# Two transformer-style blocks with mixers, a dense layer and mixture-of-experts layers

A Trainium2 kernel in Tile, and a series of changes to it. Each change is traced through the code, then its result is given.

The kernel keeps 256 tokens of width 1024 in one SBUF tile `x` and updates it through `mixer1`, `moe1` and a two-layer `Block2`. Most weights of `Block2` stream from HBM through the `raw` and `spl` pools, are split into high and low parts, and are multiplied on `nc.tensor` by `mm3` as three products accumulated in PSUM. The PSUM tiles that `K.ps()` gives in `Block2` come from a tag `ps` with eight buffers, each a [P, 512] fp32 tile, and are read out by `nc.scalar` or `nc.vector`. In `Block2.moe` a software-pipelined loop of 57 steps walks 8 experts of 7 slices, carrying `todo` from one step to the next and the sums of an expert in `accs`; a conditional block then handles counts above `cap`. Tile derives the waits from the reads and writes of each tile and gives out slots per tag in the order of first writes.

## The inputs

The reference program's inputs, by name, type and shape:

~~~text
x: float32 [1, 256, 1024]
positions: int32 [1, 256]
g_mix: float32 [1, 1024]
w_in: float32 [1, 1024, 2208]
g_cq: float32 [1, 256]
w_uq: float32 [1, 256, 8, 96]
g_ckv: float32 [1, 128]
w_uk: float32 [1, 128, 8, 64]
w_uv: float32 [1, 128, 8, 64]
g_qn: float32 [1, 96]
g_kn: float32 [1, 96]
g_mla_out: float32 [1, 512]
rw_mu: float32 [1, 1792]
rw_w0: float32 [1, 512]
rw_w2: float32 [1, 64, 512]
rw_a0: float32 [1, 512]
rw_a2: float32 [1, 64, 512]
rw_g2: float32 [1, 128, 512]
rw_k_k: float32 [1, 512]
rw_k_a: float32 [1, 512]
rw_r_k: float32 [1, 8, 64]
rw_lnx_g: float32 [1, 512]
rw_lnx_b: float32 [1, 512]
w_o: float32 [1, 1024, 1024]
g_ffn: float32 [1, 1024]
w_group: float32 [1, 1024, 4]
b_group: float32 [1, 4]
w_expert: float32 [1, 1024, 32]
b_expert: float32 [1, 32]
w_gate: float32 [1, 32, 1024, 256]
w_up: float32 [1, 32, 1024, 256]
w_down: float32 [1, 32, 256, 1024]
p_2: float32 [2, 1, 256, 256]
w_in_2: float32 [2, 1024, 1536]
pool_w_2: float32 [2, 4, 128, 128]
pool_scale_2: float32 [2, 512]
conv_w_2: float32 [2, 31, 512]
conv_b_2: float32 [2, 512]
conv_ln_g_2: float32 [2, 512]
conv_ln_b_2: float32 [2, 512]
conv_pw_2: float32 [2, 512, 512]
w_out_2: float32 [2, 1024, 1024]
ln1_g_2: float32 [2, 1024]
ln1_b_2: float32 [2, 1024]
dense_w1_2: float32 [1, 1024, 2816]
dense_w3_2: float32 [1, 1024, 2816]
dense_w2_2: float32 [1, 2816, 1024]
router_w_2: float32 [1, 1024, 8]
exp_w1_2: float32 [1, 8, 1024, 3584]
exp_w3_2: float32 [1, 8, 1024, 3584]
exp_w2_2: float32 [1, 8, 3584, 1024]
ln2_g_2: float32 [2, 1024]
ln2_b_2: float32 [2, 1024]
ple_gate_w_2: float32 [2, 1024, 1024]
ple_w_2: float32 [2, 256, 1024]
~~~

## The kernel

This version passes the check below. Parts that the changes do not touch are left out, as marked.

~~~python
import math
from contextlib import ExitStack
import concourse.bass as bass
import concourse.tile as tile
from concourse import mybir
from concourse.masks import make_identity
F32 = mybir.dt.float32
F32R = mybir.dt.float32r
I32 = mybir.dt.int32
U32 = mybir.dt.uint32
AF = mybir.ActivationFunctionType
ALU = mybir.AluOpType
AX = mybir.AxisListType
PSUM = bass.MemoryType.PSUM
ADD, SUB, MUL = ALU.add, ALU.subtract, ALU.mult
MAX, MIN, EQ = ALU.max, ALU.min, ALU.is_equal
P = 128
D = 1024
KC = D // P
NT = 2
TOK = 256
NEG = -1.0e30
INV_FREQ = [10000.0 ** (-i / 16.0) for i in range(16)]
# ... lines 24 to 26 left out
TWO_PI_INV = 1.0 / (2.0 * math.pi)
class Kern:
    def __init__(self, nc, tc, ctx):
        self.nc, self.tc, self.ctx = nc, tc, ctx
        self.n = 0
        self.const = ctx.enter_context(tc.tile_pool(name="const", bufs=1))
    def nm(self, s):
        self.n += 1
        return f"{s}_{self.n}"
    def psum(self, ctx, bufs=8, name="ps"):
        return ctx.enter_context(self.tc.tile_pool(name=name, bufs=bufs, space=PSUM))
    def ps(self, pool=None):
        return (pool or self.ps_pool).tile([P, 512], F32, tag="ps", name=self.nm("ps"))
    def t(self, pool, shape, dt=F32, tag=None, bufs=None):
        n = self.nm(tag or "t")
        if tag is None:
            tag = n
        kw = {} if bufs is None else {"bufs": bufs}
        return pool.tile(list(shape), dt, tag=tag, name=n, **kw)
    def c(self, shape, dt=F32):
        return self.t(self.const, shape, dt)
    def base_consts(self):
        nc = self.nc
        self.one = self.c([P, 1])
        nc.vector.memset(self.one, 1.0)
        self.ident = self.c([P, P])
        make_identity(nc, self.ident)
        self.ones = self.c([P, P])
        nc.gpsimd.memset(self.ones, 1.0)
        self.upper = self.c([P, P])
        nc.gpsimd.memset(self.upper, 1.0)
        nc.gpsimd.affine_select(out=self.upper, in_=self.upper, pattern=[[1, P]], compare_op=ALU.is_gt,
                                fill=0.0, base=0, channel_multiplier=-1)
    def stream_pools(self, ctx, raw=6, split=3, side="left"):
        tc = self.tc
        self.raw = ctx.enter_context(tc.tile_pool(name="raw", bufs=raw, reuse_waits="tile", side=side))
        self.spl = ctx.enter_context(tc.tile_pool(name="spl", bufs=split, reuse_waits="tile", side=side))
    def load(self, src, kc, n):
        r = self.t(self.raw, [P, kc, n], F32, tag="raw")
        self.nc.sync.dma_start(r, src.rearrange("(k p) n -> p k n", p=P))
        return r
# ... lines 68 to 80 left out
    def mm3(self, out, a, b, first, last):
        mm = self.nc.tensor.matmul
        mm(out, a[0], b[0], start=first, stop=False)
        mm(out, a[0], b[1], start=False, stop=False)
        mm(out, a[1], b[0], start=False, stop=last)
    def warm(self, func, after=None):
        src = self.one if after is None else after
        o = self.c([P, 1])
        self.nc.scalar.activation(o, src, func, scale=0.0, bias=self.one)
# ... lines 90 to 112 left out
    def rstd(self, pool, ss, n, eps, shape=None):
        nc = self.nc
        v = self.t(pool, list(ss.shape), F32, tag="rstd", bufs=4)
        nc.vector.tensor_scalar(v, ss, 1.0 / n, eps, op0=MUL, op1=ADD)
        nc.vector.reciprocal(v, v)
        nc.scalar.activation(v, v, AF.Sqrt)
        return v
    def transpose_rows(self, rows, hi, lo, col=None, bias=None, full=None):
        nc = self.nc
        for c in range(KC):
# ... lines 123 to 133 left out
def mixer1(K, a, x, late, beside):
    nc, tc = K.nc, K.tc
    with ExitStack() as ctx:
        def open_pool(name, bufs=1, side="left"):
            cx = ctx.enter_context(ExitStack())
            p_ = cx.enter_context(tc.tile_pool(name=name, bufs=bufs, reuse_waits="tile", side=side))
            return cx, p_
# ... lines 141 to 144 left out
        tmpA = ctxA.enter_context(tc.tile_pool(name="m1At", bufs=2, reuse_waits="tile"))
        K.stream_pools(ctxA, 4, 3)
        K.ps_pool = K.psum(ctxA)
        T = lambda shape, dt=F32: K.t(pool, shape, dt)
        L = lambda shape, dt=F32: K.t(poolL, shape, dt)
        A = lambda shape, dt=F32: K.t(poolA, shape, dt)
        W = lambda shape, tag, dt=F32, bufs=None: K.t(tmp, shape, dt, tag=tag, bufs=bufs)
        WB = lambda shape, tag, dt=F32, bufs=None: K.t(tmpB, shape, dt, tag=tag, bufs=bufs)
        WC = lambda shape, tag, dt=F32, bufs=None: K.t(tmpC, shape, dt, tag=tag, bufs=bufs)
        WA = lambda shape, tag, dt=F32, bufs=None: K.t(tmpA, shape, dt, tag=tag, bufs=bufs)
# ... lines 155 to 236 left out
        def feats(col0, width, each):
            for m in range(width // P):
                if m % 2 == 0:
                    w = K.split(early[0] if col0 == 1952 else w_in(col0 + m * P))
                ps = K.ps()
                for c in range(KC):
                    K.mm3(ps[:, :TOK], tuple(z[:, c, (m % 2) * P:(m % 2 + 1) * P] for z in w),
                          tuple(z[:, c, :] for z in hT), c == 0, c == KC - 1)
                each(m, ps[:, :TOK])
        def shifted(dst, ps, f):
            nc.scalar.activation(dst, ps, AF.Copy, scale=omu[:, f:f + 1])
            nc.vector.scalar_tensor_tensor(dst[:, 1:], ps[:, :TOK - 1], cols["mu"][:, f:f + 1], dst[:, 1:],
                                           op0=MUL, op1=ADD)
# ... lines 250 to 280 left out
        SC = -math.exp(-0.5)
# ... lines 282 to 300 left out
        X = L([P, 4, NT, 6, 64])
        BK = L([P, 4, NT, 4, 64])
# ... lines 303 to 305 left out
        def r_each(m, ps):
            shifted(rr[:, m, :], ps, m)
            nc.vector.tensor_tensor(sl(X, m, 0, 1), nat(rr[:, m, :]), nat(ei[:, m, :]), op=MUL)
# ... lines 309 to 311 left out
        def k_each(m, ps):
            shifted(kr[:, m, :], ps, 4 + m)
            nc.scalar.activation(kk[:, m, :], kr[:, m, :], AF.Copy, scale=cols["k_k"][:, m:m + 1])
            sq = WA([P, TOK], "sq")
            nc.scalar.activation(sq, kk[:, m, :], AF.Square)
            nc.tensor.matmul(kn[32 * m:32 * m + 32, :TOK], bo[:, 48:80], sq, start=True, stop=True)
            ka = WA([P, TOK], "ka")
            nc.vector.tensor_scalar(ka, ag[:, m, :], cols["k_a"][:, m:m + 1], oka[:, m:m + 1], op0=MUL, op1=ADD)
            nc.vector.tensor_tensor(kr[:, m, :], kr[:, m, :], ka, op=MUL)
            nc.vector.tensor_tensor(sl(BK, m, 1, 2), nat(kr[:, m, :]), nat(ev[:, m, :]), op=MUL)
        feats(928, 512, k_each)
        def v_each(m, ps):
            f = 8 + m
            for t in range(NT):
                dst = X[:, m, t, 4:6, :].rearrange("p j s -> p (j s)")
                nc.scalar.activation(dst, ps[:, t * P:(t + 1) * P], AF.Copy, scale=omu[:, f:f + 1])
                lo_ = 1 - t
                nc.vector.scalar_tensor_tensor(dst[:, lo_:], ps[:, t * P + lo_ - 1:t * P + P - 1],
                                               cols["mu"][:, f:f + 1], dst[:, lo_:], op0=MUL, op1=ADD)
# ... lines 331 to 357 left out
        tmpC = ctxC.enter_context(tc.tile_pool(name="m1Ct", bufs=2, reuse_waits="tile"))
# ... lines 359 to 406 left out
        SCALE = 96 ** -0.5
# ... lines 408 to 498 left out
        tmpB = ctxB.enter_context(tc.tile_pool(name="m1Bt", bufs=2, reuse_waits="tile", side="right"))
        hf = lambda j: slice(64 * j, 64 * j + 64)
        HG, GR = [], []
# ... lines 502 to 520 left out
        def level(u, lev):
            o = WB([P, 4, P], "Hl", bufs=6)
            nc.gpsimd.tensor_tensor(o, HG[u[0]][:, 4 * u[1]:4 * u[1] + 4, :],
                                    lmask[:, lev, :].unsqueeze(1).to_broadcast([P, 4, P]), op=MUL)
            return o
        def each4(lhs, rhs, n=P):
            ps = K.ps()
            for h in range(4):
                nc.tensor.matmul(ps[:, h * n:(h + 1) * n], lhs[:, h, :], rhs(h), start=True, stop=True)
            return ps[:, :4 * n].rearrange("p (h s) -> p h s", h=4)
# ... lines 531 to 552 left out
        UV = [K.t(poolB, [P, 512]) for _ in range(4)]
        BKr = []
        TPT = K.t(poolB, [P, 4, 4, 64])
        Uv = [K.t(poolB, [P, 8, 64]) for _ in range(NT)]
        for t in range(NT):
# ... lines 558 to 569 left out
            VV = WB([P, 512], "Hl", bufs=6)
# ... lines 571 to 589 left out
        S = None
        for c in range(4):
# ... lines 592 to 630 left out
            if c < 3:
                S = S2
# ... lines 633 to 637 left out
        late_pool = lambda name, bufs: late.enter_context(tc.tile_pool(name=name, bufs=bufs, reuse_waits="tile", side="right"))
        poolD, tmpD = late_pool("m1D", 1), late_pool("m1Dt", 2)
        K.stream_pools(late, 2, 2, "right")
        WD = lambda shape, tag, dt=F32, bufs=None: K.t(tmpD, shape, dt, tag=tag, bufs=bufs)
# ... lines 642 to 672 left out
        for m in range(4):
# ... lines 674 to 678 left out
            nc.vector.scalar_tensor_tensor(cat[1][:, m, :], ps[:, :TOK], gcol, cat[0][:, m, :], op0=MUL, op1=SUB)
    def finish():
        for nh in range(2):
            ps = [K.ps() for _ in range(NT)]
            for h in range(2):
                w = ahead[h] if nh == 0 else w_o(nh, h)
                for t in range(NT):
                    for c in range(4):
                        cc = 4 * h + c
                        K.mm3(ps[t], tuple(z[:, cc, t * P:(t + 1) * P] for z in cat),
                              tuple(z[:, c, :] for z in w), cc == 0, cc == KC - 1)
            for t in range(NT):
                o = x[:, t, nh * 512:(nh + 1) * 512]
                nc.vector.tensor_tensor(o, ps[t], o, op=ADD)
    return finish
def iota_row(K, pool, n, base=0, dt=F32):
    nc = K.nc
    it = K.t(pool, [P, n], I32, tag=f"ioti{n}", bufs=1)
    nc.gpsimd.iota(it, pattern=[[1, n]], base=base, channel_multiplier=0)
    o = K.t(pool, [P, n], F32, tag=f"iotf{n}", bufs=1)
    nc.gpsimd.tensor_copy(o, it)
    return o
def top2(K, pool, vals, iota, n, scale=None):
    nc = K.nc
    W = lambda shape, tag, dt=F32: K.t(pool, shape, dt, tag=tag, bufs=2)
# ... lines 704 to 716 left out
def moe1_small(K, a, pool):
    nc = K.nc
    T = lambda shape: K.t(pool, shape)
    E = 32
# ... lines 721 to 729 left out
def moe1(K, a, x, wpool, small, cap=32):
    nc, tc = K.nc, K.tc
    E, F = 32, 256
    with ExitStack() as ctx:
        def open_pool(name, bufs=1):
            return ctx.enter_context(tc.tile_pool(name=name, bufs=bufs, reuse_waits="tile", side="right"))
        pool, tmp, more = open_pool("e1"), open_pool("e1t", 2), open_pool("e1w")
        T = lambda shape, dt=F32: K.t(pool, shape, dt)
        W = lambda shape, tag, dt=F32, bufs=None: K.t(tmp, shape, dt, tag=tag, bufs=bufs)
# ... lines 739 to 830 left out
        for g in range(8):
# ... lines 832 to 887 left out
            for h in range(2):
# ... lines 889 to 896 left out
                for t in range(NT):
                    for z in dh:
                        nc.tensor.matmul(acc[2 * t + h], hotT[:, t * P:(t + 1) * P], z[:, hs],
                                         start=(g == 0 and z is dh[0]), stop=(g == 7 and z is dh[1]))
        for t in range(NT):
            for h in range(2):
                o = x[:, t, h * 512:(h + 1) * 512]
                nc.vector.tensor_tensor(o, acc[2 * t + h], o, op=ADD)
        ps = K.ps()
        for t in range(NT):
            nc.tensor.matmul(ps[:, :E], K.ones, A[:, t, :], start=(t == 0), stop=(t == 1))
        most, mosti = T([P, 1]), T([P, 1], I32)
        nc.vector.tensor_reduce(most, ps[:, :E], axis=AX.X, op=MAX)
        nc.vector.tensor_copy(mosti, most)
        n = nc.values_load(mosti[0:1, 0:1], min_val=0, max_val=TOK)
        with tc.If(n > cap):
            tT = W([P, KC, TOK], "xg")
            for k in range(KC):
                ps = K.ps()
                for t in range(NT):
                    for i in range(2):
                        nc.tensor.matmul(ps[:, t * P:(t + 1) * P], xn[i].bitcast(F32)[:, t, k * P:(k + 1) * P], K.ident,
                                         start=(i == 0), stop=(i == 1))
                nc.vector.tensor_scalar(tT[:, k, :], ps[:, :TOK], gp[:, k:k + 1], None, op0=MUL)
            with tc.For_i(0, E, 1) as e:
                w = K.t(wpool, [P, 2, KC, F], F32, tag="gu")
                nc.sync.dma_start(w[:, 0], a["w_gate"][0, bass.ds(e, 1)].rearrange("e (p k) f -> p (e k) f", k=KC))
                nc.sync.dma_start(w[:, 1], a["w_up"][0, bass.ds(e, 1)].rearrange("e (p k) f -> p (e k) f", k=KC))
                v = K.t(wpool, [P, 2, D], F32, tag="dn")
                nc.sync.dma_start(v, a["w_down"][0, bass.ds(e, 1)].rearrange("e (p k) d -> p (e k) d", k=2))
                for t in range(NT):
                    ps = K.ps()
                    for k in range(KC):
                        nc.tensor.matmul(ps, tT[:, k, t * P:(t + 1) * P], w[:, :, k, :], start=(k == 0), stop=(k == KC - 1))
                    sg, hid = W([P, F], "sg", bufs=1), W([P, F], "hid")
                    nc.scalar.activation(sg, ps[:, :F], AF.Silu)
                    nc.vector.tensor_tensor(hid.rearrange("q (k p) -> q p k", k=2), sg.rearrange("q (p k) -> q p k", k=2),
                                            ps[:, F:].rearrange("q (p k) -> q p k", k=2), op=MUL)
                    pt = K.ps()
                    for k in range(2):
                        nc.tensor.transpose(pt[:, k * P:(k + 1) * P], hid[:, k * P:(k + 1) * P], K.ident)
                    hT = W([P, 2, P], "hT")
                    nc.scalar.activation(hT, pt[:, :256].rearrange("p (k s) -> p k s", k=2), AF.Copy)
                    for h in range(2):
                        ps = K.ps()
                        for k in range(2):
                            nc.tensor.matmul(ps, hT[:, k, :], v[:, k, h * 512:(h + 1) * 512], start=(k == 0), stop=(k == 1))
                        o = x[:, t, h * 512:(h + 1) * 512]
                        nc.vector.scalar_tensor_tensor(o, ps, over[:, t, 0:1], o, op0=MUL, op1=ADD)
                sh = W([P, NT, E], "sh")
                nc.vector.tensor_copy(sh, over)
                nc.vector.tensor_copy(over[:, :, 0:E - 1], sh[:, :, 1:E])
ALPHA = 4.0 ** 0.25
PARTS = 4
class Block2:
    def __init__(self, K, a, x):
        self.K, self.a, self.x = K, a, x
    def room(self, pool, xg_bufs):
        self.pool, self.xg_bufs = pool, xg_bufs
        self.pw = self.T([P, NT, D])
    def phase(self, name, f, *args):
        with self.K.tc.tile_pool(name=name, bufs=2, reuse_waits="tile") as self.tmp:
            f(*args)
    def T(self, shape, dt=F32):
        return self.K.t(self.pool, shape, dt)
    def W(self, shape, tag, dt=F32, bufs=None):
        return self.K.t(self.tmp, shape, dt, tag=tag, bufs=bufs)
    def pair(self, tag="xT", bufs=1):
        return (self.W([P, KC, TOK], tag + "h", F32R, bufs), self.W([P, KC, TOK], tag + "l", F32R, bufs))
    def params(self, pool):
        with self.K.tc.tile_pool(name="pst", bufs=2, side="right") as tmp:
            self.params_(pool, tmp)
    def params_(self, pool, tmp):
        K, a = self.K, self.a
        row = lambda ap: ap.rearrange("l (n p) -> (l n) p", p=P)
        self.cols = K.columns(pool, [
            ("scale", row(a["pool_scale_2"])), ("cb", row(a["conv_b_2"])), ("lg", row(a["conv_ln_g_2"])),
            ("lb", row(a["conv_ln_b_2"]))] + [
            (f"w{l}", a["conv_w_2"][l].rearrange("j (c p) -> (j c) p", p=P)) for l in range(2)], tmp)
    def pads(self):
        K, nc = self.K, self.K.nc
        self.rc = self.W([P, 4, TOK], "rc", bufs=1)
        cnt = iota_row(K, self.tmp, 16, base=1)
        for g in range(4):
            nc.gpsimd.memset(self.rc[:, g, 16:], 1.0 / (2 << g))
            nc.gpsimd.tensor_scalar(self.rc[:, g, :16], cnt, float(2 << g), None, op0=MIN)
        nc.vector.reciprocal(self.rc[:, :, :16], self.rc[:, :, :16])
        self.vpad = self.W([P, 4, TOK + 30], "vpad", bufs=1)
        nc.gpsimd.memset(self.vpad[:, :, 0:30], 0.0)
        self.upad = self.W([P, 4, TOK + 16], "upad", bufs=1)
        nc.gpsimd.memset(self.upad[:, :, 0:16], 0.0)
    def rows_T(self, hl):
        K, nc = self.K, self.K.nc
        for t in range(NT):
            for q in range(2):
                ps = K.ps()
                for c in range(4):
                    cc = 4 * q + c
                    nc.tensor.transpose(ps[:, c * P:(c + 1) * P], self.x[:, t, cc * P:(cc + 1) * P], K.ident)
                o = lambda z: z[:, 4 * q:4 * q + 4, t * P:(t + 1) * P]
                K.split(ps.rearrange("p (c t) -> p c t", c=4), hi=o(hl[0]), lo=o(hl[1]))
    def feat(self, hl, wh, m, ps):
        K = self.K
        k0 = 0
        total = sum(w[0].shape[1] for w in wh)
        for w in wh:
            for c in range(w[0].shape[1]):
                K.mm3(ps, tuple(z[:, c, m * P:(m + 1) * P] for z in w), tuple(z[:, k0 + c, :] for z in hl),
                      k0 + c == 0, k0 + c == total - 1)
            k0 += w[0].shape[1]
    def quarter(self, src, q, h):
        return self.K.split(self.K.load(src[q * 512:(q + 1) * 512, h * 512:(h + 1) * 512], 4, 512), parts=PARTS)
    def rows_out(self, hl, src, acc, halves=(0, 1), ahead={}):
        K = self.K
        for q in halves:
            for h in range(2):
                w = ahead[q, h] if (q, h) in ahead else self.quarter(src, q, h)
                for t in range(NT):
                    for c in range(4):
                        cc = 4 * q + c
                        K.mm3(acc[t][h], tuple(z[:, cc, t * P:(t + 1) * P] for z in hl),
                              tuple(z[:, c, :] for z in w), cc == 0, cc == KC - 1)
    def norm(self, acc, gname, bname, l, tag="gb", bufs=1):
        K, nc, a, x = self.K, self.K.nc, self.a, self.x
        gb = self.W([P, 2, D], tag, bufs=bufs)
        nc.scalar.dma_start(gb[:, 0, :], a[gname][l:l + 1, :].to_broadcast([P, D]))
        nc.scalar.dma_start(gb[:, 1, :], a[bname][l:l + 1, :].to_broadcast([P, D]))
        for t in range(NT):
            st = self.W([P, 2, 6], "bst")
            for h in range(2):
                o = x[:, t, h * 512:(h + 1) * 512]
                if acc is not None:
                    nc.vector.scalar_tensor_tensor(o, o, ALPHA, acc[t][h], op0=MUL, op1=ADD)
                nc.vector.bn_stats(st[:, h, :], o)
            mv = self.W([P, 2], "mv")
            nc.vector.bn_aggr(mv, st.rearrange("p a b -> p (a b)"))
            rs = K.rstd(self.tmp, mv[:, 1:2], 1, 1e-5)
            o = x[:, t, :]
            nc.vector.scalar_tensor_tensor(o, o, mv[:, 0:1], gb[:, 0, :], op0=SUB, op1=MUL)
            nc.vector.scalar_tensor_tensor(o, o, rs, gb[:, 1, :], op0=MUL, op1=ADD)
    def mixer_part(self, l):
        self.mixer(l)
        self.ple_part(l)
    def mixer(self, l):
        K, nc, a, x = self.K, self.K.nc, self.a, self.x
        col = lambda n, m: self.cols[n][:, 4 * l + m:4 * l + m + 1]
        self.pads()
        xT = self.pair()
        self.rows_T(xT)
        win = a["w_in_2"][l]
        blk = lambda c0: [K.split(K.load(win[q * 512:(q + 1) * 512, c0:c0 + 512], 4, 512), parts=PARTS) for q in range(2)]
        taps = lambda m, j: self.cols[f"w{l}"][:, 4 * j + m:4 * j + m + 1]
        w = blk(0)
        pw = self.W([P, 4, P], "poolw", bufs=1)
        nc.scalar.dma_start(pw, a["pool_w_2"][l].rearrange("g c d -> c g d"))
        ds = []
        for m in range(4):
            ps = K.ps()
# ... lines 1055 to 1058 left out
            for q in range(m + 1):
                s1 = self.W([P, TOK + 16], "win", bufs=3)
                nc.gpsimd.tensor_copy(s1[:, 0:1 << q], s0[:, 0:1 << q])
                nc.gpsimd.tensor_tensor(s1[:, 1 << q:], s0[:, 1 << q:], s0[:, :TOK + 16 - (1 << q)], op=ADD)
                s0 = s1
            d = self.W([P, TOK], "pd", bufs=4)
            nc.gpsimd.tensor_tensor(d, s0[:, 16:], self.rc[:, m, :], op=MUL)
            nc.gpsimd.tensor_tensor(d, d, u[:, 16:], op=SUB)
            ds.append(d)
        wg, wv = blk(1024), blk(512)
        y = self.W([P, 4, TOK], "cy", bufs=1)
        for m in range(4):
            pg, pv = K.ps(), K.ps()
            self.feat(xT, wg, m, pg[:, :TOK])
            self.feat(xT, wv, m, pv[:, :TOK])
            sg = self.W([P, TOK], "sgate")
            nc.scalar.activation(sg, pg[:, :TOK], AF.Sigmoid)
            v = self.vpad[:, m, :]
            nc.vector.tensor_tensor(v[:, 30:], sg, pv[:, :TOK], op=MUL)
        for j in range(31):
            for m in range(2):
                v = self.vpad[:, m, j:j + TOK]
                if j == 0:
                    nc.vector.tensor_scalar(y[:, m, :], v, taps(m, 0), col("cb", m), op0=MUL, op1=ADD)
                else:
                    nc.vector.scalar_tensor_tensor(y[:, m, :], v, taps(m, j), y[:, m, :], op0=MUL, op1=ADD)
        for m in range(2, 4):
            ps = K.ps()
            for j in range(31):
                if j % 16 == 0:
                    diag = self.W([P, 16, P], "diag", bufs=2)
                if j % 2:
                    nc.scalar.activation(diag[:, j % 16, :], K.ident, AF.Copy, scale=taps(m, j))
                else:
                    nc.gpsimd.tensor_scalar(diag[:, j % 16, :], K.ident, taps(m, j), None, op0=MUL)
                nc.tensor.matmul(ps[:, :TOK], diag[:, j % 16, :], self.vpad[:, m, j:j + TOK], start=(j == 0), stop=(j == 30))
            nc.scalar.activation(y[:, m, :], ps[:, :TOK], AF.Identity, bias=col("cb", m))
        cat = self.pair("cat")
        for m in range(4):
            ps = K.ps()
            nc.tensor.matmul(ps[:, :TOK], pw[:, m, :], ds[m], start=True, stop=True)
            nc.scalar.activation(cat[0][:, m, :], ps[:, :TOK], AF.Copy, scale=col("scale", m))
            nc.vector.scalar_tensor_tensor(cat[1][:, m, :], ps[:, :TOK], col("scale", m), cat[0][:, m, :], op0=MUL, op1=SUB)
        wo = {(0, h): self.quarter(a["w_out_2"][l], 0, h) for h in range(2)}
        ps = K.ps()
        for m in range(4):
            nc.tensor.matmul(ps[:, :TOK], K.ones, y[:, m, :], start=(m == 0), stop=(m == 3))
        acc = [[K.ps() for _ in range(2)] for _ in range(NT)]
        sq = self.W([P, 4, TOK], "rc", bufs=1)
        self.rows_out(cat, a["w_out_2"][l], acc, (0,), wo)
        for m in range(4):
            nc.vector.scalar_tensor_tensor(y[:, m, :], ps[:, :TOK], -1.0 / 512, y[:, m, :], op0=MUL, op1=ADD)
            nc.scalar.activation(sq[:, m, :], y[:, m, :], AF.Square)
        ps = K.ps()
        for m in range(4):
            nc.tensor.matmul(ps[:, :TOK], K.ones, sq[:, m, :], start=(m == 0), stop=(m == 3))
        rs = K.rstd(self.tmp, ps[:, :TOK], 512, 1e-5)
        sp = self.W([P, KC, TOK], "xTl", F32R, 1)
        sp = (sp[:, 0:4, :], sp[:, 4:8, :])
        for m in range(4):
            nc.vector.tensor_tensor(y[:, m, :], y[:, m, :], rs, op=MUL)
            nc.scalar.activation(y[:, m, :], y[:, m, :], AF.Silu, scale=col("lg", m), bias=col("lb", m))
            K.split(y[:, m, :], hi=sp[0][:, m, :], lo=sp[1][:, m, :])
        w = [K.split(K.load(a["conv_pw_2"][l], 4, 512), parts=PARTS)]
        for m in range(4):
            ps = K.ps()
            self.feat(sp, w, m, ps[:, :TOK])
            K.split(ps[:, :TOK], hi=cat[0][:, 4 + m, :], lo=cat[1][:, 4 + m, :])
        self.rows_out(cat, a["w_out_2"][l], acc, (1,))
        self.norm(acc, "ln1_g_2", "ln1_b_2", l, tag="xTh")
    def ple_part(self, l):
        K, nc, a = self.K, self.K.nc, self.a
# ... lines 1131 to 1135 left out
        for c in range(2):
            ps = K.ps()
            for t in range(NT):
                nc.tensor.transpose(ps[:, t * P:(t + 1) * P], pr[t][:, c * P:(c + 1) * P], K.ident)
            K.split(ps[:, :TOK], hi=pT[0][:, c, :], lo=pT[1][:, c, :])
        w = K.split(K.load(a["ple_w_2"][l], 2, D), parts=PARTS)
        for t in range(NT):
            for h in range(2):
                ps = K.ps()
                for c in range(2):
                    K.mm3(ps, tuple(z[:, c, t * P:(t + 1) * P] for z in pT),
                          tuple(z[:, c, h * 512:(h + 1) * 512] for z in w), c == 0, c == 1)
                nc.scalar.activation(self.pw[:, t, h * 512:(h + 1) * 512], ps, AF.Copy)
    def ple(self, l):
        K, nc, a, x = self.K, self.K.nc, self.a, self.x
        xT = self.pair()
        self.rows_T(xT)
        acc = [[K.ps() for _ in range(2)] for _ in range(NT)]
        self.rows_out(xT, a["ple_gate_w_2"][l], acc)
        for t in range(NT):
            for h in range(2):
                g = self.W([P, 512], "pg")
                nc.scalar.activation(g, acc[t][h], AF.Sigmoid)
                nc.vector.tensor_tensor(g, g, self.pw[:, t, h * 512:(h + 1) * 512], op=MUL)
                o = x[:, t, h * 512:(h + 1) * 512]
                nc.vector.tensor_tensor(o, o, g, op=ADD)
    def dense(self):
        K, nc, a = self.K, self.K.nc, self.a
        xT = self.pair()
        self.rows_T(xT)
        acc = [[K.ps() for _ in range(2)] for _ in range(NT)]
        nf = 2816 // P
        todo = None
# ... lines 1169 to 1192 left out
    def moe(self, cap=P):
        K, nc, tc, a, x = self.K, self.K.nc, self.K.tc, self.a, self.x
        E, NS = 8, 7
# ... lines 1196 to 1217 left out
        for t in range(NT):
            f8, w1, w2 = top2(K, self.tmp, lt[:, t, :], iota, E)
            c1, o1 = self.W([P, E], "c1"), self.W([P, E], "o1")
            nc.vector.tensor_scalar(o1, it, f8[:, 0:1], None, op0=EQ)
            nc.vector.scalar_tensor_tensor(A[:, t, :], it, f8[:, 1:2], o1, op0=EQ, op1=ADD)
            nc.vector.tensor_scalar(c1, it, f8[:, 0:1], w1, op0=EQ, op1=MUL)
            nc.vector.tensor_scalar(comb[:, t, :], it, f8[:, 1:2], w2, op0=EQ, op1=MUL)
            nc.vector.tensor_tensor(comb[:, t, :], comb[:, t, :], c1, op=ADD)
        ps = K.ps()
        for t in range(NT):
            o = ps[:, t * E:(t + 1) * E]
            nc.tensor.matmul(o, K.upper, A[:, t, :], start=True, stop=(t == 0))
            if t == 1:
                nc.tensor.matmul(o, K.ones, A[:, 0, :], start=False, stop=True)
        nc.vector.scalar_tensor_tensor(slot, ps[:, :2 * E].rearrange("p (t e) -> p t e", t=2), 1.0, A, op0=ADD, op1=MUL)
        nc.vector.tensor_scalar(slot, slot, -1.0, None, op0=ADD)
        xs = (self.W([P, NT, D], "xTh", F32R, 1), self.W([P, NT, D], "xTl", F32R, 1))
        for t in range(NT):
            nc.scalar.activation(xs[0][:, t, :], x[:, t, :], AF.Copy)
            nc.gpsimd.tensor_tensor(xs[1][:, t, :], x[:, t, :], xs[0][:, t, :], op=SUB)
        slots = iota
        if cap < P:
            slots = self.T([P, P])
            nc.gpsimd.tensor_copy(slots, iota)
            nc.gpsimd.memset(slots[:, cap:], -7.0)
        ps = K.ps()
        for t in range(NT):
            nc.tensor.matmul(ps[:, :E], K.ones, A[:, t, :], start=(t == 0), stop=(t == 1))
        most, cnt = self.T([P, 1]), self.T([P, E])
        mosti, cnti = self.T([P, 1], I32), self.T([P, E], I32)
        nc.vector.tensor_copy(cnt, ps[:, :E])
        nc.vector.tensor_reduce(most, cnt, axis=AX.X, op=MAX)
        nc.vector.tensor_copy(mosti, most)
        nc.vector.tensor_copy(cnti, cnt)
        for t in range(NT):
            nc.scalar.mul(x[:, t, :], x[:, t, :], ALPHA)
        def gather(hots, n, g):
            for k in range(KC):
                ps = K.ps()
                for i in range(2):
                    for t in range(NT):
                        nc.tensor.matmul(ps[:, i * n:(i + 1) * n], xs[i][:, t, k * P:(k + 1) * P], hots(t),
                                         start=(t == 0), stop=(t == NT - 1))
                nc.scalar.activation(g[0][:, k, :n], ps[:, :n], AF.Copy)
                nc.vector.tensor_copy(g[1][:, k, :n], ps[:, n:2 * n])
        def half(src, g, off, s):
            c0 = s * 512
            ps = K.ps()
            for q in range(2):
                w = K.split(K.load(src[q * 512:(q + 1) * 512, c0:c0 + 512], 4, 512))
                for c in range(4):
                    cc = 4 * q + c
                    K.mm3(ps, tuple(z[:, cc, off:off + P] for z in g), tuple(z[:, c, :] for z in w),
                          cc == 0, cc == KC - 1)
            return ps
        def hidden(pg, pu):
            sg, hd = self.W([P, 512], "sg"), self.W([P, 512], "hd")
            nc.scalar.activation(sg, pg, AF.Silu)
            nc.vector.tensor_tensor(hd, sg, pu, op=MUL)
            return hd
        def turned(hd):
            pt = K.ps()
            for c in range(4):
                nc.tensor.transpose(pt[:, c * P:(c + 1) * P], hd[:, c * P:(c + 1) * P], K.ident)
            hT = (self.W([P, 512], "hTh", F32R), self.W([P, 512], "hTl", F32R))
            return K.split(pt, hi=hT[0], lo=hT[1])
        def down(w2, hT, acc, s):
            c0 = s * 512
            for q in range(2):
                w = K.split(K.load(w2[c0 + q * 256:c0 + (q + 1) * 256, :], 2, D))
                for c in range(2):
                    cc = 2 * q + c
                    for h in range(2):
                        K.mm3(acc[h], tuple(z[:, cc * P:(cc + 1) * P] for z in hT),
                              tuple(z[:, c, h * 512:(h + 1) * 512] for z in w),
                              s == 0 and cc == 0, s == NS - 1 and cc == 3)
        def finish(acc, hotT, weight):
            for h in range(2):
                d = (self.W([P, 512], "dh", F32R, 1), self.W([P, 512], "dl", F32R, 1))
                K.split(acc[h], hi=d[0], lo=d[1])
                for t in range(NT):
                    ps = K.ps()
                    for i in range(2):
                        nc.tensor.matmul(ps, hotT[:, t, :], d[i], start=(i == 0), stop=(i == 1))
                    o = x[:, t, h * 512:(h + 1) * 512]
                    nc.vector.scalar_tensor_tensor(o, ps, weight(t), o, op0=MUL, op1=ADD)
        def transposed(hots):
            ps = K.ps()
            for t in range(NT):
                nc.tensor.transpose(ps[:, t * P:(t + 1) * P], hots(t).bitcast(F32), K.ident)
            hotT = self.W([P, NT, P], "hotT", F32R)
            nc.vector.tensor_copy(hotT, ps[:, :TOK].rearrange("p (t q) -> p t q", t=2))
            return hotT
        def pair_of(e):
            h = self.W([P, NT, 2, P], "hot", F32R)
            for t in range(NT):
                for i in range(2):
                    nc.vector.tensor_scalar(h[:, t, i, :], slots, slot[:, t, e + i:e + i + 1], None, op0=EQ)
            g = (self.W([P, KC, TOK], "xgh", F32R, self.xg_bufs), self.W([P, KC, TOK], "xgl", F32R, self.xg_bufs))
            gather(lambda t: h[:, t].rearrange("p e s -> p (e s)"), 2 * P, g)
            return g, h
        todo = None
        gs = {0: pair_of(0)}
        accs = {}
        for i in range(E * NS + 1):
            e, s = divmod(i, NS)
            if e < E:
                g = gs[e // 2][0]
                pg = half(a["exp_w1_2"][0, e], g, (e % 2) * P, s)
            if todo is not None:
                e_, s_, hd_ = todo
                hT = turned(hd_)
            if e < E:
                pu = half(a["exp_w3_2"][0, e], g, (e % 2) * P, s)
                hd = hidden(pg, pu)
            if e % 2 and s == NS - self.xg_bufs and e + 1 < E:
                gs[e // 2 + 1] = pair_of(e + 1)
            if todo is not None:
                if s_ == 0:
                    accs[e_] = [K.ps() for _ in range(2)]
                down(a["exp_w2_2"][0, e_], hT, accs[e_], s_)
                if s_ == NS - 1:
                    finish(accs[e_], transposed(lambda t: gs[e_ // 2][1][:, t, e_ % 2, :]), lambda t: comb[:, t, e_:e_ + 1])
            todo = (e, s, hd)
        n = nc.values_load(mosti[0:1, 0:1], min_val=0, max_val=TOK)
        with tc.If(n > cap):
            for r0 in range(cap, TOK, P):
                sl, cb, ci = self.W([P, NT, E], "fsl", bufs=1), self.W([P, NT, E], "fcb", bufs=1), self.W([P, E], "fci", F32, 1)
                nc.vector.tensor_scalar(sl, slot, -float(r0), None, op0=ADD)
                nc.vector.tensor_copy(cb, comb)
                nc.vector.tensor_copy(ci, cnt)
                with tc.For_i(0, E, 1) as e:
                    ce = self.W([P, 1], "fce", I32, 1)
                    nc.vector.tensor_copy(ce, ci[:, 0:1])
                    ne_ = nc.values_load(ce[0:1, 0:1], min_val=0, max_val=TOK)
                    with tc.If(ne_ > r0):
                        h2 = self.W([P, NT, P], "fhot", F32R, 1)
                        for t in range(NT):
                            nc.vector.tensor_scalar(h2[:, t, :], iota, sl[:, t, 0:1], None, op0=EQ)
                        g = (self.W([P, KC, TOK], "xgh", F32R, self.xg_bufs), self.W([P, KC, TOK], "xgl", F32R, self.xg_bufs))
                        gather(lambda t: h2[:, t, :], P, g)
                        hotT = transposed(lambda t: h2[:, t, :])
                        pick = lambda n_: a[n_][0, bass.ds(e, 1)].rearrange("e k f -> (e k) f")
                        acc = [K.ps() for _ in range(2)]
                        for s in range(NS):
                            hd = hidden(half(pick("exp_w1_2"), g, 0, s), half(pick("exp_w3_2"), g, 0, s))
                            down(pick("exp_w2_2"), turned(hd), acc, s)
                        finish(acc, hotT, lambda t: cb[:, t, 0:1])
                    for z, shp in ((sl, [P, NT, E]), (cb, [P, NT, E])):
                        s2 = self.W(shp, "fsh", bufs=2)
                        nc.vector.tensor_copy(s2, z)
                        nc.vector.tensor_copy(z[:, :, 0:E - 1], s2[:, :, 1:E])
                    s3 = self.W([P, E], "fs3", bufs=1)
                    nc.vector.tensor_copy(s3, ci)
                    nc.vector.tensor_copy(ci[:, 0:E - 1], s3[:, 1:E])
        self.norm(None, "ln2_g_2", "ln2_b_2", 1, tag="xgh", bufs=self.xg_bufs)
def whole(tc, a, out):
    nc = tc.nc
    with ExitStack() as ctx:
        K = Kern(nc, tc, ctx)
        x = K.c([P, NT, D])
        for t in range(NT):
            nc.sync.dma_start(x[:, t, :], a["x"][0, t * P:(t + 1) * P, :])
        K.base_consts()
        B = Block2(K, a, x)
        b2c = ctx.enter_context(tc.tile_pool(name="b2c", bufs=1))
        with ExitStack() as late:
            small = []
            def beside():
                B.params(b2c)
                small.extend(moe1_small(K, a, b2c))
            w_out = mixer1(K, a, x, late, beside)
            K.ps_pool = K.psum(ctx)
            c1 = ctx.enter_context(ExitStack())
            wpool = c1.enter_context(tc.tile_pool(name="wp", bufs=5, reuse_waits="tile"))
            w_out()
        moe1(K, a, x, wpool, small)
        c1.close()
        with ExitStack() as c2:
            pool = c2.enter_context(tc.tile_pool(name="b2", bufs=1, reuse_waits="tile"))
            K.stream_pools(c2, 5, 4)
            B.room(pool, 2)
            for l in range(2):
                B.phase(f"mix{l}", B.mixer_part, l)
                if l == 0:
                    B.phase("ffn", B.dense)
                else:
                    B.phase("moe", B.moe)
                B.phase(f"ple{l}", B.ple, l)
        nc.sync.dma_start(out.rearrange("b (t p) d -> p (b t) d", p=P), x)
_INS = ['x', 'positions', 'g_mix', 'w_in', 'g_cq', 'w_uq', 'g_ckv', 'w_uk', 'w_uv', 'g_qn', 'g_kn', 'g_mla_out',
        'rw_mu', 'rw_w0', 'rw_w2', 'rw_a0', 'rw_a2', 'rw_g2', 'rw_k_k', 'rw_k_a', 'rw_r_k', 'rw_lnx_g', 'rw_lnx_b',
        'w_o', 'g_ffn', 'w_group', 'b_group', 'w_expert', 'b_expert', 'w_gate', 'w_up', 'w_down', 'p_2', 'w_in_2',
        'pool_w_2', 'pool_scale_2', 'conv_w_2', 'conv_b_2', 'conv_ln_g_2', 'conv_ln_b_2', 'conv_pw_2', 'w_out_2',
        'ln1_g_2', 'ln1_b_2', 'dense_w1_2', 'dense_w3_2', 'dense_w2_2', 'router_w_2', 'exp_w1_2', 'exp_w3_2',
        'exp_w2_2', 'ln2_g_2', 'ln2_b_2', 'ple_gate_w_2', 'ple_w_2']
_OUT = ((1, 256, 1024), 'float32')
def kernel(**inputs):
    import numpy as _np
    import concourse.bacc as _bacc
    from concourse.bass_utils import run_bass_kernel_spmd as _run
    nc = _bacc.Bacc("TRN2", target_bir_lowering=False, num_devices=1)
    arrays, args = {}, {}
    for name in _INS:
        a = _np.ascontiguousarray(inputs[name])
        arrays[f"in_{name}_dram"] = a
        args[name] = nc.dram_tensor(f"in_{name}_dram", a.shape, mybir.dt.from_np(a.dtype), kind="ExternalInput").ap()
    dt = mybir.dt.from_np(_np.dtype(_OUT[1]))
    out = nc.dram_tensor("out_0_dram", _OUT[0], dt, kind="ExternalOutput").ap()
# ... lines 1427 to 1431 left out
~~~

## The check

Each version is built for the chip and then run in the instruction-level simulator with its race detector on. The run must end, and the outputs must be finite and agree with the reference within bounds. A version can fail by a data race (a PSUM bank conflict among them), a semaphore race, a deadlock, NaN or inf, wrong values, a read of memory that it has not written, or a refusal by the build. The simulator fills memory that was never written with NaN and refuses most reads of bytes that still belong to an earlier tile. Tile gives a tile its slot at its first write; tiles of one tag take their slots in the order in which the code first writes them, while other ready work may be reordered; a deadlock over slots is found when the kernel is built.

## Change 1, to the kernel above

~~~diff
--- before.py
+++ after.py
@@ -948,6 +948,7 @@
                 nc.vector.tensor_copy(over[:, :, 0:E - 1], sh[:, :, 1:E])
 ALPHA = 4.0 ** 0.25
 PARTS = 4
+AT = 1
 class Block2:
     def __init__(self, K, a, x):
         self.K, self.a, self.x = K, a, x
@@ -1270,8 +1271,8 @@
                     K.mm3(ps, tuple(z[:, cc, off:off + P] for z in g), tuple(z[:, c, :] for z in w),
                           cc == 0, cc == KC - 1)
             return ps
-        def hidden(pg, pu):
-            sg, hd = self.W([P, 512], "sg"), self.W([P, 512], "hd")
+        def hidden(pg, pu, tag="hd", bufs=2):
+            sg, hd = self.W([P, 512], "sg"), self.W([P, 512], tag, bufs=bufs)
             nc.scalar.activation(sg, pg, AF.Silu)
             nc.vector.tensor_tensor(hd, sg, pu, op=MUL)
             return hd
@@ -1316,11 +1317,45 @@
             g = (self.W([P, KC, TOK], "xgh", F32R, self.xg_bufs), self.W([P, KC, TOK], "xgl", F32R, self.xg_bufs))
             gather(lambda t: h[:, t].rearrange("p e s -> p (e s)"), 2 * P, g)
             return g, h
+        def rest():
+            n = nc.values_load(mosti[0:1, 0:1], min_val=0, max_val=TOK)
+            with tc.If(n > cap):
+                for r0 in range(cap, TOK, P):
+                    sl, cb, ci = self.W([P, NT, E], "fsl", bufs=1), self.W([P, NT, E], "fcb", bufs=1), self.W([P, E], "fci", F32, 1)
+                    nc.vector.tensor_scalar(sl, slot, -float(r0), None, op0=ADD)
+                    nc.vector.tensor_copy(cb, comb)
+                    nc.vector.tensor_copy(ci, cnt)
+                    with tc.For_i(0, E, 1) as e:
+                        ce = self.W([P, 1], "fce", I32, 1)
+                        nc.vector.tensor_copy(ce, ci[:, 0:1])
+                        ne_ = nc.values_load(ce[0:1, 0:1], min_val=0, max_val=TOK)
+                        with tc.If(ne_ > r0):
+                            h2 = self.W([P, NT, P], "fhot", F32R, 1)
+                            for t in range(NT):
+                                nc.vector.tensor_scalar(h2[:, t, :], iota, sl[:, t, 0:1], None, op0=EQ)
+                            g = (self.W([P, KC, TOK], "xgh", F32R, self.xg_bufs), self.W([P, KC, TOK], "xgl", F32R, self.xg_bufs))
+                            gather(lambda t: h2[:, t, :], P, g)
+                            hotT = transposed(lambda t: h2[:, t, :])
+                            pick = lambda n_: a[n_][0, bass.ds(e, 1)].rearrange("e k f -> (e k) f")
+                            acc = [K.ps() for _ in range(2)]
+                            for s in range(NS):
+                                hd = hidden(half(pick("exp_w1_2"), g, 0, s), half(pick("exp_w3_2"), g, 0, s), "fhd", 1)
+                                down(pick("exp_w2_2"), turned(hd), acc, s)
+                            finish(acc, hotT, lambda t: cb[:, t, 0:1])
+                        for z, shp in ((sl, [P, NT, E]), (cb, [P, NT, E])):
+                            s2 = self.W(shp, "fsh", bufs=2)
+                            nc.vector.tensor_copy(s2, z)
+                            nc.vector.tensor_copy(z[:, :, 0:E - 1], s2[:, :, 1:E])
+                        s3 = self.W([P, E], "fs3", bufs=1)
+                        nc.vector.tensor_copy(s3, ci)
+                        nc.vector.tensor_copy(ci[:, 0:E - 1], s3[:, 1:E])
         todo = None
         gs = {0: pair_of(0)}
         accs = {}
         for i in range(E * NS + 1):
             e, s = divmod(i, NS)
+            if i == E * NS - AT:
+                rest()
             if e < E:
                 g = gs[e // 2][0]
                 pg = half(a["exp_w1_2"][0, e], g, (e % 2) * P, s)
@@ -1339,37 +1374,6 @@
                 if s_ == NS - 1:
                     finish(accs[e_], transposed(lambda t: gs[e_ // 2][1][:, t, e_ % 2, :]), lambda t: comb[:, t, e_:e_ + 1])
             todo = (e, s, hd)
-        n = nc.values_load(mosti[0:1, 0:1], min_val=0, max_val=TOK)
-        with tc.If(n > cap):
-            for r0 in range(cap, TOK, P):
-                sl, cb, ci = self.W([P, NT, E], "fsl", bufs=1), self.W([P, NT, E], "fcb", bufs=1), self.W([P, E], "fci", F32, 1)
-                nc.vector.tensor_scalar(sl, slot, -float(r0), None, op0=ADD)
-                nc.vector.tensor_copy(cb, comb)
-                nc.vector.tensor_copy(ci, cnt)
-                with tc.For_i(0, E, 1) as e:
-                    ce = self.W([P, 1], "fce", I32, 1)
-                    nc.vector.tensor_copy(ce, ci[:, 0:1])
-                    ne_ = nc.values_load(ce[0:1, 0:1], min_val=0, max_val=TOK)
-                    with tc.If(ne_ > r0):
-                        h2 = self.W([P, NT, P], "fhot", F32R, 1)
-                        for t in range(NT):
-                            nc.vector.tensor_scalar(h2[:, t, :], iota, sl[:, t, 0:1], None, op0=EQ)
-                        g = (self.W([P, KC, TOK], "xgh", F32R, self.xg_bufs), self.W([P, KC, TOK], "xgl", F32R, self.xg_bufs))
-                        gather(lambda t: h2[:, t, :], P, g)
-                        hotT = transposed(lambda t: h2[:, t, :])
-                        pick = lambda n_: a[n_][0, bass.ds(e, 1)].rearrange("e k f -> (e k) f")
-                        acc = [K.ps() for _ in range(2)]
-                        for s in range(NS):
-                            hd = hidden(half(pick("exp_w1_2"), g, 0, s), half(pick("exp_w3_2"), g, 0, s))
-                            down(pick("exp_w2_2"), turned(hd), acc, s)
-                        finish(acc, hotT, lambda t: cb[:, t, 0:1])
-                    for z, shp in ((sl, [P, NT, E]), (cb, [P, NT, E])):
-                        s2 = self.W(shp, "fsh", bufs=2)
-                        nc.vector.tensor_copy(s2, z)
-                        nc.vector.tensor_copy(z[:, :, 0:E - 1], s2[:, :, 1:E])
-                    s3 = self.W([P, E], "fs3", bufs=1)
-                    nc.vector.tensor_copy(s3, ci)
-                    nc.vector.tensor_copy(ci[:, 0:E - 1], s3[:, 1:E])
         self.norm(None, "ln2_g_2", "ln2_b_2", 1, tag="xgh", bufs=self.xg_bufs)
 def whole(tc, a, out):
     nc = tc.nc
~~~

The overflow block moves from after the expert loop into `rest()`, called before the last full step (`AT = 1`), and its `hidden` result goes into its own one-buffer tag `fhd`. Two things are to be checked: whether the partial sums in `accs[7]` keep their PSUM slots across `rest()`, and whether `gs[3]`'s `xgh`, `xgl` and `hot` tiles and the pending `hd` stay intact until their later reads.

`E * NS - AT` is 55, so `rest()` is called at the head of the step with `e` = 7 and `s` = 6. `accs[7]` was taken at step 50, where `s_` is 0. `down` has added `s_` = 0 to 4; the last two additions and `finish(accs[7], ...)` belong to steps 55 and 56. Two of the eight `ps` slots stay held across the block. Its body writes 36 `ps` tiles: 8 in `gather`, 1 in `transposed`, 2 for `acc`, 21 over seven slices, 4 in `finish`. It therefore uses all eight slots, and a conditional block is scheduled as one unit that needs them free. Six are.

`gs[3]` holds one of two `xgh` and `xgl` slots, `gs[2]` is no longer read, and `fhot` and `fhd` keep `hot` and `hd` untouched.

The circle is over `ps`. The block waits for the slots of `accs[7]`. Those wait for `finish`, which needs `turned(hd_)`. Its `pt` is a `ps` tile first written after the body's tiles, so it waits for the block.

Verdict: it deadlocks.

Result: the version deadlocked.

~~~text
DeadlockException: Deadlock detected!
Tile ps_2793_15148 (needed by I-15107, BassTileConditionalBlock from kernel.py::1322) is waiting for a slot of tag 'ps' of pool 'ps' (bufs=8); only 2 of that tag's slots are held (by ps_2678_14563, ps_2679_14564), but this control-flow block can't start until as many are free as its body uses.
If the tiles on a line above must be live at the same time, raise bufs= for their tag or give some of them another tag.
  line 1431, in kernel: with tile.TileContext(nc) as tc:
~~~

## Change 2, to the kernel above

~~~diff
--- before.py
+++ after.py
@@ -948,6 +948,7 @@
                 nc.vector.tensor_copy(over[:, :, 0:E - 1], sh[:, :, 1:E])
 ALPHA = 4.0 ** 0.25
 PARTS = 4
+AT = 2
 class Block2:
     def __init__(self, K, a, x):
         self.K, self.a, self.x = K, a, x
@@ -1270,8 +1271,8 @@
                     K.mm3(ps, tuple(z[:, cc, off:off + P] for z in g), tuple(z[:, c, :] for z in w),
                           cc == 0, cc == KC - 1)
             return ps
-        def hidden(pg, pu):
-            sg, hd = self.W([P, 512], "sg"), self.W([P, 512], "hd")
+        def hidden(pg, pu, tag="hd", bufs=2):
+            sg, hd = self.W([P, 512], "sg"), self.W([P, 512], tag, bufs=bufs)
             nc.scalar.activation(sg, pg, AF.Silu)
             nc.vector.tensor_tensor(hd, sg, pu, op=MUL)
             return hd
@@ -1316,11 +1317,45 @@
             g = (self.W([P, KC, TOK], "xgh", F32R, self.xg_bufs), self.W([P, KC, TOK], "xgl", F32R, self.xg_bufs))
             gather(lambda t: h[:, t].rearrange("p e s -> p (e s)"), 2 * P, g)
             return g, h
+        def rest():
+            n = nc.values_load(mosti[0:1, 0:1], min_val=0, max_val=TOK)
+            with tc.If(n > cap):
+                for r0 in range(cap, TOK, P):
+                    sl, cb, ci = self.W([P, NT, E], "fsl", bufs=1), self.W([P, NT, E], "fcb", bufs=1), self.W([P, E], "fci", F32, 1)
+                    nc.vector.tensor_scalar(sl, slot, -float(r0), None, op0=ADD)
+                    nc.vector.tensor_copy(cb, comb)
+                    nc.vector.tensor_copy(ci, cnt)
+                    with tc.For_i(0, E, 1) as e:
+                        ce = self.W([P, 1], "fce", I32, 1)
+                        nc.vector.tensor_copy(ce, ci[:, 0:1])
+                        ne_ = nc.values_load(ce[0:1, 0:1], min_val=0, max_val=TOK)
+                        with tc.If(ne_ > r0):
+                            h2 = self.W([P, NT, P], "fhot", F32R, 1)
+                            for t in range(NT):
+                                nc.vector.tensor_scalar(h2[:, t, :], iota, sl[:, t, 0:1], None, op0=EQ)
+                            g = (self.W([P, KC, TOK], "xgh", F32R, self.xg_bufs), self.W([P, KC, TOK], "xgl", F32R, self.xg_bufs))
+                            gather(lambda t: h2[:, t, :], P, g)
+                            hotT = transposed(lambda t: h2[:, t, :])
+                            pick = lambda n_: a[n_][0, bass.ds(e, 1)].rearrange("e k f -> (e k) f")
+                            acc = [K.ps() for _ in range(2)]
+                            for s in range(NS):
+                                hd = hidden(half(pick("exp_w1_2"), g, 0, s), half(pick("exp_w3_2"), g, 0, s), "fhd", 1)
+                                down(pick("exp_w2_2"), turned(hd), acc, s)
+                            finish(acc, hotT, lambda t: cb[:, t, 0:1])
+                        for z, shp in ((sl, [P, NT, E]), (cb, [P, NT, E])):
+                            s2 = self.W(shp, "fsh", bufs=2)
+                            nc.vector.tensor_copy(s2, z)
+                            nc.vector.tensor_copy(z[:, :, 0:E - 1], s2[:, :, 1:E])
+                        s3 = self.W([P, E], "fs3", bufs=1)
+                        nc.vector.tensor_copy(s3, ci)
+                        nc.vector.tensor_copy(ci[:, 0:E - 1], s3[:, 1:E])
         todo = None
         gs = {0: pair_of(0)}
         accs = {}
         for i in range(E * NS + 1):
             e, s = divmod(i, NS)
+            if i == E * NS - AT:
+                rest()
             if e < E:
                 g = gs[e // 2][0]
                 pg = half(a["exp_w1_2"][0, e], g, (e % 2) * P, s)
@@ -1339,37 +1374,6 @@
                 if s_ == NS - 1:
                     finish(accs[e_], transposed(lambda t: gs[e_ // 2][1][:, t, e_ % 2, :]), lambda t: comb[:, t, e_:e_ + 1])
             todo = (e, s, hd)
-        n = nc.values_load(mosti[0:1, 0:1], min_val=0, max_val=TOK)
-        with tc.If(n > cap):
-            for r0 in range(cap, TOK, P):
-                sl, cb, ci = self.W([P, NT, E], "fsl", bufs=1), self.W([P, NT, E], "fcb", bufs=1), self.W([P, E], "fci", F32, 1)
-                nc.vector.tensor_scalar(sl, slot, -float(r0), None, op0=ADD)
-                nc.vector.tensor_copy(cb, comb)
-                nc.vector.tensor_copy(ci, cnt)
-                with tc.For_i(0, E, 1) as e:
-                    ce = self.W([P, 1], "fce", I32, 1)
-                    nc.vector.tensor_copy(ce, ci[:, 0:1])
-                    ne_ = nc.values_load(ce[0:1, 0:1], min_val=0, max_val=TOK)
-                    with tc.If(ne_ > r0):
-                        h2 = self.W([P, NT, P], "fhot", F32R, 1)
-                        for t in range(NT):
-                            nc.vector.tensor_scalar(h2[:, t, :], iota, sl[:, t, 0:1], None, op0=EQ)
-                        g = (self.W([P, KC, TOK], "xgh", F32R, self.xg_bufs), self.W([P, KC, TOK], "xgl", F32R, self.xg_bufs))
-                        gather(lambda t: h2[:, t, :], P, g)
-                        hotT = transposed(lambda t: h2[:, t, :])
-                        pick = lambda n_: a[n_][0, bass.ds(e, 1)].rearrange("e k f -> (e k) f")
-                        acc = [K.ps() for _ in range(2)]
-                        for s in range(NS):
-                            hd = hidden(half(pick("exp_w1_2"), g, 0, s), half(pick("exp_w3_2"), g, 0, s))
-                            down(pick("exp_w2_2"), turned(hd), acc, s)
-                        finish(acc, hotT, lambda t: cb[:, t, 0:1])
-                    for z, shp in ((sl, [P, NT, E]), (cb, [P, NT, E])):
-                        s2 = self.W(shp, "fsh", bufs=2)
-                        nc.vector.tensor_copy(s2, z)
-                        nc.vector.tensor_copy(z[:, :, 0:E - 1], s2[:, :, 1:E])
-                    s3 = self.W([P, E], "fs3", bufs=1)
-                    nc.vector.tensor_copy(s3, ci)
-                    nc.vector.tensor_copy(ci[:, 0:E - 1], s3[:, 1:E])
         self.norm(None, "ln2_g_2", "ln2_b_2", 1, tag="xgh", bufs=self.xg_bufs)
 def whole(tc, a, out):
     nc = tc.nc
~~~

The overflow block becomes `rest()`, called two steps before the expert loop's draining step (`AT = 2`), with its hidden activations in a separate one-buffer tag `fhd`. Two things are to be checked: whether the tiles that `rest()` takes under `xgh`, `xgl`, `hotT` and `hTh` can get slots while expert 7's are live, and whether `accs[7]` resumes its accumulation unchanged after the conditional block.

The call comes at step 54, with `e` = 7 and `s` = 5. `xgh` and `xgl` have two buffers: `gs[3]` holds one, and `gs[2]`, the other's owner, was last read by expert 5's `half` at step 41. `hotT` and `hTh` take the phase pool's two buffers. The last `hotT` was read by expert 6's `finish` at step 49, the last `hTh` by `down` at step 53. All four tags can serve `rest()`.

`accs[7]` was taken at step 50 and holds `s_` = 0 to 3; slices 4, 5 and 6 are added at steps 54 to 56, and `finish` reads it at step 56. It thus keeps two of eight `ps` slots over the block. The body writes 36 `ps` tiles, 8 of them in `gather`, so it uses all eight slots, and being scheduled as one unit it cannot enter with six.

The two slots come free only after three more `down` calls, each fed by `turned(hd_)`. The first `pt` there is a `ps` tile ordered after the body's tiles. Block, `accs[7]` and `pt` wait on each other.

Verdict: it deadlocks.

Result: the version deadlocked.

~~~text
DeadlockException: Deadlock detected!
Tile ps_2768_15025 (needed by I-14984, BassTileConditionalBlock from kernel.py::1322) is waiting for a slot of tag 'ps' of pool 'ps' (bufs=8); only 2 of that tag's slots are held (by ps_2678_14563, ps_2679_14564), but this control-flow block can't start until as many are free as its body uses.
If the tiles on a line above must be live at the same time, raise bufs= for their tag or give some of them another tag.
  line 1431, in kernel: with tile.TileContext(nc) as tc:
~~~

## Change 3, to the kernel above

~~~diff
--- before.py
+++ after.py
@@ -948,6 +948,7 @@
                 nc.vector.tensor_copy(over[:, :, 0:E - 1], sh[:, :, 1:E])
 ALPHA = 4.0 ** 0.25
 PARTS = 4
+VT = (0, 0)
 class Block2:
     def __init__(self, K, a, x):
         self.K, self.a, self.x = K, a, x
@@ -1076,23 +1077,26 @@
             v = self.vpad[:, m, :]
             nc.vector.tensor_tensor(v[:, 30:], sg, pv[:, :TOK], op=MUL)
         for j in range(31):
-            for m in range(2):
-                v = self.vpad[:, m, j:j + TOK]
-                if j == 0:
-                    nc.vector.tensor_scalar(y[:, m, :], v, taps(m, 0), col("cb", m), op0=MUL, op1=ADD)
-                else:
-                    nc.vector.scalar_tensor_tensor(y[:, m, :], v, taps(m, j), y[:, m, :], op0=MUL, op1=ADD)
+            for m in range(4):
+                if m < 2 or j < VT[m - 2]:
+                    v = self.vpad[:, m, j:j + TOK]
+                    if j == 0:
+                        nc.vector.tensor_scalar(y[:, m, :], v, taps(m, 0), col("cb", m), op0=MUL, op1=ADD)
+                    else:
+                        nc.vector.scalar_tensor_tensor(y[:, m, :], v, taps(m, j), y[:, m, :], op0=MUL, op1=ADD)
         for m in range(2, 4):
             ps = K.ps()
-            for j in range(31):
-                if j % 16 == 0:
+            n = VT[m - 2]
+            for j in range(n, 31):
+                if (j - n) % 16 == 0:
                     diag = self.W([P, 16, P], "diag", bufs=2)
-                if j % 2:
-                    nc.scalar.activation(diag[:, j % 16, :], K.ident, AF.Copy, scale=taps(m, j))
-                else:
-                    nc.gpsimd.tensor_scalar(diag[:, j % 16, :], K.ident, taps(m, j), None, op0=MUL)
-                nc.tensor.matmul(ps[:, :TOK], diag[:, j % 16, :], self.vpad[:, m, j:j + TOK], start=(j == 0), stop=(j == 30))
-            nc.scalar.activation(y[:, m, :], ps[:, :TOK], AF.Identity, bias=col("cb", m))
+                i = (j - n) % 16
+                nc.scalar.activation(diag[:, i, :], K.ident, AF.Copy, scale=taps(m, j))
+                nc.tensor.matmul(ps[:, :TOK], diag[:, i, :], self.vpad[:, m, j:j + TOK], start=(j == n), stop=(j == 30))
+            if n:
+                nc.vector.tensor_tensor(y[:, m, :], ps[:, :TOK], y[:, m, :], op=ADD)
+            else:
+                nc.scalar.activation(y[:, m, :], ps[:, :TOK], AF.Identity, bias=col("cb", m))
         cat = self.pair("cat")
         for m in range(4):
             ps = K.ps()
~~~

All `diag` matrices are now built by `nc.scalar` instead of alternating with `nc.gpsimd`, and `VT`, set to `(0, 0)`, parametrises how many taps of chunks 2 and 3 run on `nc.vector`. Two things are to be checked: whether each `diag[:, i, :]` is rewritten only after its matmul has read it, and whether `ps` starts and stops once over all 31 taps.

`VT` is `(0, 0)`, so `n` is 0 and `i` is `j % 16`. Each of chunks 2 and 3 takes two `diag` tiles: taps 0 to 15 fill `i` = 0 to 15, taps 16 to 30 fill `i` = 0 to 14. Inside a tile each `diag[:, i, :]` is written once by `nc.scalar` and read once by the matmul on the next line. Four tiles share two slots. Chunk 3's first tile waits for the 16 matmuls of chunk 2's first, which need scalar writes of `diag` and values of `vpad` that all come earlier. The Trainium skill's "ScalarE: Activation LUTs" gives an activation as `func(scale * in + bias)` with per-partition scale, so `K.ident` becomes the diagonal of taps for even `j` too, as it already did for odd `j`. The place holds.

`ps` is a fresh `K.ps()` per chunk, 512 fp32 wide and thus a bank to itself. `start=(j == n)` is true at 0 only and `stop` at 30 only, over 31 matmuls. `j < VT[m - 2]` is never true, so `nc.vector` adds no tap to these chunks. The `Identity` activation writes each once, with its bias.

Verdict: it passes the check.

Result: the version passed the check.

## Change 4, on top of change 3

~~~diff
--- before.py
+++ after.py
@@ -948,7 +948,6 @@
                 nc.vector.tensor_copy(over[:, :, 0:E - 1], sh[:, :, 1:E])
 ALPHA = 4.0 ** 0.25
 PARTS = 4
-VT = (0, 0)
 class Block2:
     def __init__(self, K, a, x):
         self.K, self.a, self.x = K, a, x
@@ -1076,9 +1075,10 @@
             nc.scalar.activation(sg, pg[:, :TOK], AF.Sigmoid)
             v = self.vpad[:, m, :]
             nc.vector.tensor_tensor(v[:, 30:], sg, pv[:, :TOK], op=MUL)
+        on_v = (31, 31, 21, 0)
         for j in range(31):
             for m in range(4):
-                if m < 2 or j < VT[m - 2]:
+                if j < on_v[m]:
                     v = self.vpad[:, m, j:j + TOK]
                     if j == 0:
                         nc.vector.tensor_scalar(y[:, m, :], v, taps(m, 0), col("cb", m), op0=MUL, op1=ADD)
@@ -1086,7 +1086,7 @@
                         nc.vector.scalar_tensor_tensor(y[:, m, :], v, taps(m, j), y[:, m, :], op0=MUL, op1=ADD)
         for m in range(2, 4):
             ps = K.ps()
-            n = VT[m - 2]
+            n = on_v[m]
             for j in range(n, 31):
                 if (j - n) % 16 == 0:
                     diag = self.W([P, 16, P], "diag", bufs=2)
@@ -1097,19 +1097,10 @@
                 nc.vector.tensor_tensor(y[:, m, :], ps[:, :TOK], y[:, m, :], op=ADD)
             else:
                 nc.scalar.activation(y[:, m, :], ps[:, :TOK], AF.Identity, bias=col("cb", m))
-        cat = self.pair("cat")
-        for m in range(4):
-            ps = K.ps()
-            nc.tensor.matmul(ps[:, :TOK], pw[:, m, :], ds[m], start=True, stop=True)
-            nc.scalar.activation(cat[0][:, m, :], ps[:, :TOK], AF.Copy, scale=col("scale", m))
-            nc.vector.scalar_tensor_tensor(cat[1][:, m, :], ps[:, :TOK], col("scale", m), cat[0][:, m, :], op0=MUL, op1=SUB)
-        wo = {(0, h): self.quarter(a["w_out_2"][l], 0, h) for h in range(2)}
         ps = K.ps()
         for m in range(4):
             nc.tensor.matmul(ps[:, :TOK], K.ones, y[:, m, :], start=(m == 0), stop=(m == 3))
-        acc = [[K.ps() for _ in range(2)] for _ in range(NT)]
         sq = self.W([P, 4, TOK], "rc", bufs=1)
-        self.rows_out(cat, a["w_out_2"][l], acc, (0,), wo)
         for m in range(4):
             nc.vector.scalar_tensor_tensor(y[:, m, :], ps[:, :TOK], -1.0 / 512, y[:, m, :], op0=MUL, op1=ADD)
             nc.scalar.activation(sq[:, m, :], y[:, m, :], AF.Square)
@@ -1117,6 +1108,15 @@
         for m in range(4):
             nc.tensor.matmul(ps[:, :TOK], K.ones, sq[:, m, :], start=(m == 0), stop=(m == 3))
         rs = K.rstd(self.tmp, ps[:, :TOK], 512, 1e-5)
+        cat = self.pair("cat")
+        for m in range(4):
+            ps = K.ps()
+            nc.tensor.matmul(ps[:, :TOK], pw[:, m, :], ds[m], start=True, stop=True)
+            nc.scalar.activation(cat[0][:, m, :], ps[:, :TOK], AF.Copy, scale=col("scale", m))
+            nc.vector.scalar_tensor_tensor(cat[1][:, m, :], ps[:, :TOK], col("scale", m), cat[0][:, m, :], op0=MUL, op1=SUB)
+        acc = [[K.ps() for _ in range(2)] for _ in range(NT)]
+        wo = {(0, h): self.quarter(a["w_out_2"][l], 0, h) for h in range(2)}
+        self.rows_out(cat, a["w_out_2"][l], acc, (0,), wo)
         sp = self.W([P, KC, TOK], "xTl", F32R, 1)
         sp = (sp[:, 0:4, :], sp[:, 4:8, :])
         for m in range(4):
@@ -1274,8 +1274,8 @@
                     K.mm3(ps, tuple(z[:, cc, off:off + P] for z in g), tuple(z[:, c, :] for z in w),
                           cc == 0, cc == KC - 1)
             return ps
-        def hidden(pg, pu):
-            sg, hd = self.W([P, 512], "sg"), self.W([P, 512], "hd")
+        def hidden(pg, pu, tag="hd", bufs=2):
+            sg, hd = self.W([P, 512], "sg"), self.W([P, 512], tag, bufs=bufs)
             nc.scalar.activation(sg, pg, AF.Silu)
             nc.vector.tensor_tensor(hd, sg, pu, op=MUL)
             return hd
~~~

`on_v` replaces `VT`, giving `nc.vector` 21 taps of chunk 2, the `cat`, `acc` and `wo` work moves after `rstd`, and `hidden` gains defaulted `tag` and `bufs` arguments. Two things are to be checked: whether `y[:, 2, :]` sums its bias and 31 taps exactly once, and whether the moved `acc` and `wo` tiles get slots in the new order without a circular wait.

For chunk 2, `j < on_v[m]` admits `j` = 0 to 20 on `nc.vector`; `j` = 0 is the `tensor_scalar` that adds `col("cb", m)`. The matmul loop then runs `j` = 21 to 30, with `start` at 21, `stop` at 30 and `i` = 0 to 9 of one `diag` tile. `tensor_tensor` adds `ps` to `y[:, 2, :]`, with one PSUM input. That is 21 + 10 = 31 taps and one bias. Chunk 3 has `n` = 0 and gets its bias from the `Identity` activation.

After the convolution the `ps` tiles are written in this order: the two `K.ones` sums, four for `cat`, four `acc`, four for `conv_pw_2`. The first six are released by reads placed before `acc`. `acc` then holds four of eight slots until `norm`, and the other four serve `feat`. `wo` needs two quarters, while `wg` and `wv`, loaded and split alike, held four and have been read. Of `cat` the first `rows_out` needs only `cat[..][:, 0:4]`, made from the four `pd` tiles and `pw`, so no wait points at a later tile. `hidden` keeps its defaults, `"hd"` and 2.

Verdict: it passes the check.

Result: the version passed the check.
